# A change to a kernel

A Trainium2 kernel in raw Bass. Each change is traced through the code before it is run; then its result is given, and at the end why.

## The inputs

From the reference program:

~~~python
D_MODEL = 1024
BATCH = 1
SEQ = 512
DEPTH = 2
CTX_LEN = 256
GRID_W = 64
HEAD_DIM = 64
NA_HEADS = 6
NA_KR = 8
NA_KW = 16
NA_QB = 16
NA_SPAN = NA_QB + NA_KW
SWA_HEADS = 6
SWA_KV_HEADS = 2
SWA_WINDOW = 128
SWA_BLOCK = 128
FNET_GROUPS = 4
FNET_GROUP_DIM = 64
NA_WIDTH = NA_HEADS * HEAD_DIM
SWA_WIDTH = SWA_HEADS * HEAD_DIM
SWA_KV_WIDTH = SWA_KV_HEADS * HEAD_DIM
FNET_WIDTH = FNET_GROUPS * FNET_GROUP_DIM
D_MIX = NA_WIDTH + SWA_WIDTH + FNET_WIDTH
D_IN = 3 * NA_WIDTH + SWA_WIDTH + 2 * SWA_KV_WIDTH + FNET_WIDTH
IN_SPLITS = (NA_WIDTH, 2 * NA_WIDTH, 3 * NA_WIDTH, 3 * NA_WIDTH + SWA_WIDTH,
             3 * NA_WIDTH + SWA_WIDTH + SWA_KV_WIDTH, 3 * NA_WIDTH + SWA_WIDTH + 2 * SWA_KV_WIDTH)
D_FF = 256 * ((8 * D_MODEL // 3 + 255) // 256)
N_SUB = 3
N_MOD = 3 * N_SUB
MACARON_WEIGHT = 0.5
ROPE_BASE = 10000.0
RMS_EPS = 1e-6
NEG_INF = -1e30
CHUNK = 64
N_META = 16
EPS = 1e-6
N_EVEN = (DEPTH + 1) // 2
N_ODD = DEPTH // 2
CONV_W = 4
LRU_WIDTH = D_MODEL
def setup_inputs(seed=0):
    out = dict(first_inputs(seed))
    for name, value in second_inputs(seed + 1).items():
        if name != "x":
            out[name + "_2"] = value
    return out
def setup_inputs(seed=0):
    import zlib
    import numpy as np
    out = dict(_drawn_inputs(seed))
    spreads = {}
    factors = {'g_pre': 7.904,
     'g_post': 8.0,
     'na_rpb': 8.0,
     'swa_sink': 8.0,
     'lru_b_a_2': 25.487,
     'lru_b_x_2': 12.716,
     'ssd_d_2': 17.777,
     'odd_norm_2': 2.676,
     'ssd_conv_b_2': 3.334,
     'ssd_norm_2': 3.876}
    for name, (base, spread) in spreads.items():
        noise = np.random.default_rng([zlib.crc32(name.encode()), seed]).standard_normal(out[name].shape)
        drawn = base * np.exp(spread * noise) if base else spread * noise
        out[name] = __import__('jax').numpy.asarray(drawn.astype(out[name].dtype))
    for name, factor in factors.items():
        out[name] = (out[name] * factor).astype(out[name].dtype)
    return out
~~~

## The kernel

This version passes the check below. Parts that the changes do not touch are left out, as marked.

~~~python
from contextlib import ExitStack, contextmanager
import numpy as np
import concourse.bass as bass
from concourse import mybir
F32 = mybir.dt.float32
F32R = mybir.dt.float32r
ALU = mybir.AluOpType
ACT = mybir.ActivationFunctionType
AX_X = mybir.AxisListType.X
P = 128
D = 1024
DT = D // P
SEQ = 512
CTX = 256
META = 16
T1 = SEQ + CTX
T2 = META + SEQ
TOT = META + SEQ + CTX
DEPTH = 2
F_TILES = 22
F_PARTS = [(0, 8), (8, 8), (16, 6)]
N_MOD = 9
HD = 64
GRID_W = 64
NEG = -1e30
EPS = 1e-6
QSCALE = HD ** -0.5
HEADS = 16
XBC_TILES = 12
RPB_W = 2 * GRID_W - 1
PRIME = 4
def columns():
    widths = [
        ("ident", 128), ("ones", 128), ("na_mask", GRID_W), ("swa_mask", 384), ("rope_rot", 128),
        ("four_cos", 128), ("four_sin", 128), ("ssd_mask", 128), ("sb_mask", 128), ("sb_keep", 128),
        ("g_pre", 48), ("g_post", 48), ("b_mod", 144), ("sink", 12), ("cond", 16),
        ("even_norm", 8), ("lru_cw", 32), ("lru_cb", 8), ("lru_ba", 8), ("lru_bx", 8), ("lru_lam", 8),
        ("ssd_cw", 48), ("ssd_cb", 12), ("ssd_d", 8), ("ssd_norm", 8), ("odd_norm", 8), ("final_norm", 8),
        ("dt_bias", 1), ("a_log", 1),
    ]
    at, n = {}, 0
    for name, w in widths:
        at[name] = (n, w)
        n += w
    return at, n
COL, N_COL = columns()
def unit_counts():
    ffn = sum(2 * n + 8 for _, n in F_PARTS)
    return {"ffn": ffn, "proj": 16, "out": 8}
class Chain:
    def __init__(self, eng, sem):
        self.eng, self.sem, self.n, self.off = eng, sem, 0, 0
    def __call__(self, ins):
        self.n += 1
        ins.then_inc(self.sem, 1)
        self.eng.wait_ge(self.sem, self.n + self.off)
    @contextmanager
    def loop(self, i, times, per):
        n = self.n
        self.off = i * per
        yield
        assert self.n == n + per
        self.n, self.off = n + per * times, 0
def build(nc, xT, ctxT, metaT, const, modw, wu, rpb, rope, four, four_c, gatew, out, stop=99):
    NU = wu.shape[0]
    BASE = 16512
    at = [BASE]
    def place(name, shape, dt, offset=None):
        size = 4 * int(np.prod(shape[1:]))
        if offset is None:
            offset = at[0]
            at[0] += (size + 31) // 32 * 32
        return nc.alloc_sbuf_tensor_at(name, shape, dt, offset=offset)
    XT = place("resid", [P, DT, TOT], F32)
    H = place("h_parts", [P, 2, DT, T1], F32R)
    a_arena = at[0]
    at[0] += 49664
    G = place("hidden_parts", [P, 2, DT, T1], F32R, a_arena)
    MODRING = place("mod_ring", [P, 6, 2, DT, P], F32, a_arena)
    QK = place("qk", [P, 10, T1], F32, a_arena)
    VT = place("v_tok", [P, 6, T1], F32, a_arena + 10 * T1 * 4)
    a_y = at[0]
    Y = place("y_acc", [P, DT, T1], F32)
    FC = place("four_dft", [P, 2, 4, SEQ], F32, a_y)
    FCC = place("four_dft_ctx", [P, 2, 2, CTX], F32, a_y + 2 * 4 * SEQ * 4)
    TB = place("na_bias", [P, 2, 16, GRID_W], F32, a_y)
    SB = place("scores", [P, 3, T1 + 8], F32, a_y + 8192)
    PT = place("probs_t", [P, 2, T1], F32, a_y + 8192 + 3 * (T1 + 8) * 4)
    RAW = place("w_raw", [P, 4, DT, P], F32)
    SPL = place("w_parts", [P, 2, 2, DT, P], F32R)
    a_t = at[0]
    at[0] += 20992
    TS = place("silu_gate", [P, 2, T1], F32, a_t + 6144)
    V = place("to_split", [P, 2, T1], F32, a_t)
    ACC = place("sq_sum", [P, T1], F32, a_t + 12288)
    SQ = place("squares", [P, 2, T1], F32, a_t + 6144)
    TN = place("normed", [P, 2, T1], F32, a_t + 6144)
    DG = place("rstd_diag", [P, T1], F32, a_t + 15360)
    FA = place("four_a", [P, 4, T1], F32, a_t + 6144)
    ROPE = place("rope_tab", [P, 2, SEQ], F32, a_y + 20480)
    RT = place("rope_tmp", [P, 2, SEQ], F32, a_t)
    K = place("const", [P, N_COL], F32)
    MODS = place("mods", [P, 144, 2], F32)
    ST = place("stats", [P, 4, 8], F32)
    SM = place("softmax_stats", [P, 3, 4], F32)
    LAM = place("lru_rates", [P, 8, 8], F32)
    PRM = place("primer", [P, 16], F32)
    assert at[0] <= 229344, at[0]
    a_h = BASE + DT * TOT * 4
    a_ht = a_h + 2 * DT * T2 * 4
    H2 = place("h2_parts", [P, 2, DT, T2], F32R, a_h)
    GWX = place("gate_wx", [P, 4, 2, 2, P], F32, a_ht)
    YA = place("lru_y_parts", [P, 2, DT, T2], F32R, a_arena)
    GWA = place("gate_wa", [P, 4, 2, 2, P], F32, a_arena + 2 * DT * T2 * 4)
    LX = place("lru_x", [P, DT, T2], F32, a_y)
    V2 = place("to_split2", [P, 2, T2], F32, a_t)
    PAD = place("conv_in", [P, 2, T2 + 8], F32, a_t + 6144)
    CV = place("conv_out", [P, 2, T2], F32, a_t + 10432)
    GR = place("gate_r", [P, 2, T2], F32, a_t + 6144)
    GI = place("gate_i", [P, 2, T2], F32, a_t + 10368)
    GA = place("gate_decay", [P, 2, T2], F32, a_t + 14592)
    GB = place("gate_sq", [P, T2], F32, a_t + 18816)
    TG = place("silu_g", [P, 2, T2], F32, a_t + 6144)
    TN2 = place("normed2", [P, 2, T2], F32, a_t + 6144)
    SQ2 = place("squares2", [P, 2, T2], F32, a_ht + 8192)
    Z = place("silu_z", [P, DT, T2], F32, a_arena)
    XS = place("ssd_x", [P, DT, T2], F32, a_arena + 16896)
    BC = place("ssd_bc", [P, 4, T2], F32, a_arena + 33792)
    CB = place("ssd_cb", [P, 1360], F32, a_arena + 42240)
    COLS = place("ssd_cols", [P, 3, 5, HEADS], F32, a_arena + 47680)
    XDT = place("ssd_xdt", [P, 5, D], F32, a_y)
    DTR = place("dt_rows", [P, 8, T2], F32, a_y)
    CUM = place("ssd_cum", [P, 1360], F32, a_t + 14656)
    EE = place("ssd_decay", [P, 2, T2], F32, a_t + 6144)
    WW = place("ssd_w", [P, 2, T2], F32, a_t + 10368)
    ACC2 = place("sq_sum2", [P, 2, T2], F32, a_ht)
    DG2 = place("rstd_diag2", [P, T2], F32, a_ht + 4224)
    KK = place("sb_k", [P, DT, T2], F32, a_arena)
    QQ = place("sb_q", [P, DT, SEQ], F32, a_arena + 16896)
    SG = place("sb_silu_g", [P, DT, SEQ], F32, a_arena + 33280)
    VV = place("sb_v", [P, 5, D], F32, a_y)
    V3 = place("to_split3", [P, 2, SEQ], F32, a_y + 20480)
    WA = place("sb_logw", [P, 3, T2], F32, a_t)
    WB = place("sb_sp", [P, 2, T2], F32, a_t + 6336)
    WC = place("sb_cum", [P, 2, T2 + 8], F32, a_t + 10560)
    WT = place("sb_wt", [P, 2, 640], F32, a_t + 14848)
    H3 = place("h3_parts", [P, 2, DT, SEQ], F32R, a_h)
    FIN = place("final", [P, DT, SEQ], F32, a_arena)
    PS = nc.alloc_psum_tensor("psum", [P, 4, 1024], F32)
    PSF = PS[:].rearrange("p a c -> p (a c)")
    def token_psum(u, nt):
        o = (u % 4) * 1024
        return PSF[:, o:o + nt * 2 * P].rearrange("p (t c) -> p t c", c=2 * P)
    def spans(T):
        return [(0, T2 // 2), (T2 // 2, T2)] if T == T2 else [(a, min(T, a + SEQ)) for a in range(0, T, SEQ)]
    def row2(t):
        return t.rearrange("p (a c) -> p a c", a=2)
    def twop(pair):
        return PS[:, pair].rearrange("p (a c) -> p a c", a=2)[:, :, 0:T2 // 2]
    def two(u):
        return twop(u % 4)
    def pad_row(j):
        return row2(PAD[:, j % 2, 3:3 + T2])
    PSO = {0: 0, SEQ: SEQ, T2 // 2: SEQ}
    sems = {}
    def sem(name):
        if name not in sems:
            sems[name] = nc.alloc_semaphore(name)
        return sems[name]
    const_in, x_in, mod_done_all = sem("const_in"), sem("x_in"), sem("mods_ready")
    mod_in = [sem(f"mod_in{s}") for s in range(6)]
    mod_used = sem("mod_used")
    raw_in = [sem(f"raw_in{s}") for s in range(4)]
    w_hi, w_split, unit_done = sem("w_hi"), sem("w_split"), sem("unit_done")
    silu_ready, psum_read = sem("silu_ready"), sem("psum_read")
    v_ready, v_hi, v_split = sem("v_ready"), sem("v_hi"), sem("v_split")
    sq_ready, sq_added, resid_ready = sem("sq_ready"), sem("sq_added"), sem("resid_ready")
    tot_ready, ms_ready, root_ready, diag_ready, rb_ready = (
        sem("tot_ready"), sem("ms_ready"), sem("root_ready"), sem("diag_ready"), sem("rstd_ready"))
    dve_step, act_step = sem("dve_step"), sem("act_step")
    cact_ready, mod_mm, mod_raw = sem("cact_ready"), sem("mod_mm"), sem("mod_raw")
    tab_in = sem("tab_in")
    tb_in = [sem("tb_in0"), sem("tb_in1")]
    rope_rot, rope_done = sem("rope_rot"), sem("rope_done")
    four_a_s, four_ev, four_b_s = sem("four_a"), sem("four_read"), sem("four_b")
    s_mm, s_ctx, s_max, s_exp, s_norm, s_tr, s_trc, s_pv = (
        sem("score_mm"), sem("score_ctx"), sem("score_max"), sem("score_exp"), sem("prob_ready"),
        sem("prob_tr"), sem("prob_tr_read"), sem("pv_done"))
    out_sem = sem("out_done")
    gate_w_in, pad_ready, conv_done, gate_mm, gate_read = (
# ... lines 191 to 204 left out
    def col(name, i=0, n=1, rows=P):
        a, w = COL[name]
        assert i + n <= w
        return K[0:rows, a + i:a + i + n]
    def mod_col(l, m, k, c):
        j = l * 72 + m * 8 + k
        return MODS[:, j, c:c + 1]
    subs = []
    for l in range(DEPTH):
        subs.append(dict(kind="ffn", l=l, s=0, T=T1))
        subs.append(dict(kind="mix", l=l, s=1, T=T1 if l < DEPTH - 1 else SEQ))
        subs.append(dict(kind="ffn", l=l, s=2, T=T1 if l < DEPTH - 1 else SEQ))
    whole = stop > len(subs)
    subs = subs[:stop]
# ... lines 219 to 240 left out
    SSD_TILES = [(128 * i, min(128 * i + 128, T2)) for i in range(5)]
    SSD_OFF = [0, 528, 928, 1200, 1344]
    def chunks(T):
        return [(0, SEQ, 0)] + ([(SEQ, T1, 1)] if T == T1 else [])
    def xt(m, T):
        return XT[:, m, META:META + T]
# ... lines 247 to 269 left out
        return steps
    with nc.Block() as block:
        @block.sync
        def _(sp):
            sp.dma_start(K[:], const).then_inc(const_in, 16)
            sp.dma_start(XT[:, :, META:META + SEQ], xT).then_inc(x_in, 16)
            sp.dma_start(XT[:, :, META + SEQ:TOT], ctxT).then_inc(x_in, 16)
            sp.dma_start(XT[:, :, 0:META], metaT).then_inc(x_in, 16)
            def mod_load(i, s):
                sp.dma_start(MODRING[:, s].rearrange("p a k m -> p (a k m)"),
                             modw[bass.ds(i * 6 + s, 1)].rearrange("a p n -> p (a n)")).then_inc(mod_in[s], 16)
            for s in range(6):
                mod_load(0, s)
            with sp.Fori(1, 12) as i:
                for s in range(6):
                    sp.wait_ge(mod_used, i * 6 + (s - 5))
                    mod_load(i, s)
            def w_load(u, s):
                sp.dma_start(RAW[:, s].rearrange("p k m -> p (k m)"),
                             wu[bass.ds(u, 1)].rearrange("a p n -> p (a n)")).then_inc(raw_in[s], 16)
            for u in range(4):
                w_load(u, u)
            loops = n_units // 4
            with sp.Fori(1, loops) as i:
                for s in range(4):
                    sp.wait_ge(w_split, i * 4 + (s - 3))
                    w_load(i * 4 + s, s)
            for u in range(loops * 4, n_units):
                sp.wait_ge(w_split, u - 3)
                w_load(u, u % 4)
        @block.gpsimd
        def _(pool):
            def low_part(u, s, i=0):
                pool.wait_ge(w_hi, u + 1)
                pool.tensor_tensor(SPL[:, s % 2, 1], RAW[:, s], SPL[:, s % 2, 0].bitcast(F32),
                                   ALU.subtract).then_inc(w_split, 1)
            loops = n_units // 4
            with pool.Fori(0, loops) as i:
                for s in range(4):
                    low_part(i * 4 + s, s)
            for u in range(loops * 4, n_units):
                low_part(u, u % 4)
        @block.scalar
        def _(act):
            step = Chain(act, act_step)
            def high_part(u0, i, j):
                u = u0 + j
                if u >= n_units:
                    return
                act.wait_ge(raw_in[u % 4], (i + (u // 4 + 1)) * 16)
                if u >= 2:
                    act.wait_ge(unit_done, i * 4 + (u - 1))
                act.activation(SPL[:, u % 2, 0], RAW[:, u % 4], ACT.Copy).then_inc(w_hi, 1)
            def split_high(dst, src, e):
                act.wait_ge(v_ready, e + 1)
                act.activation(dst, src, ACT.Copy).then_inc(v_hi, 1)
            def squares(src, T, sq, wait=None):
                for m in range(DT):
                    if wait:
                        act.wait_ge(wait[0], wait[1] + m)
                    act.wait_ge(sq_added, sq + m - 1)
                    act.activation(SQ[:, m % 2, 0:T], src(m), ACT.Square).then_inc(sq_ready, 1)
            def root(q):
                act.wait_ge(ms_ready, q + 1)
                act.activation(ST[:, 1, :], ST[:, 0, :], ACT.Sqrt).then_inc(root_ready, 1)
            def pre_apply(sub, e0, T):
                for k in range(DT):
                    split_high(H[:, 0, k, 0:T], V[:, k % 2, 0:T], e0 + k)
            def ffn(sub, b):
                T = sub["T"]
                u, e, silu, pr = b["u"], b["e"] + 8, b["silu"], b["pr"]
                for part, (f0, nf) in enumerate(F_PARTS):
                    with act.Fori(0, nf // 2) as i:
                        for j in range(4):
                            act.wait_ge(unit_done, i * 4 + (u + j + 1))
                            high_part(u, i, j + 2)
                            if j < 2:
                                act.wait_ge(v_ready, i * 2 + (e + j - 1))
                                act.activation(TS[:, j, 0:T], PS[:, (u + j) % 4, 0:T], ACT.Silu).then_inc(silu_ready, 1)
                            else:
                                split_high(G[:, 0, bass.ds(i * 2 + (j - 2), 1), 0:T].rearrange("p a t -> p (a t)"),
                                           V[:, j - 2, 0:T], i * 2 + (e + j - 2))
                    u += 2 * nf
# ... lines 353 to 357 left out
            def out_units(sub, u, pr, sq, T, accumulate):
                with act.Fori(0, 2) as i:
                    for j in range(4):
                        act.wait_ge(unit_done, i * 4 + (u + j + 1))
                        high_part(u, i, j + 2)
                        if accumulate:
                            act.wait_ge(psum_read, i * 4 + (pr + j + 1))
                            act.wait_ge(sq_added, i * 4 + (sq + j - 1))
                            act.activation(SQ[:, j % 2, 0:T], Y[:, bass.ds(i * 4 + j, 1), 0:T].rearrange("p a t -> p (a t)"),
                                           ACT.Square).then_inc(sq_ready, 1)
            def mix(sub, b):
# ... lines 369 to 375 left out
                for j in range(16):
                    act.wait_ge(unit_done, u + j + 1)
                    high_part(u, 0, j + 2)
                for r in range(4):
                    act.wait_ge(four_a_s, 4 * mx + r + 1)
# ... lines 381 to 385 left out
                def bias_load(h):
                    for hf in range(2):
                        act.dma_start(TB[hf * HD:hf * HD + HD, h % 2, 1:15, :],
                                      rpb[l * 6 + h, :, 1 - hf:15 - hf]).then_inc(tb_in[h % 2], 16)
# ... lines 390 to 393 left out
                N = len(steps)
# ... lines 395 to 423 left out
            def unit_steps(u, n):
                for j in range(n):
                    act.wait_ge(unit_done, u + j + 1)
                    high_part(u, 0, j + 2)
                    yield j
# ... lines 429 to 524 left out
            def xbc_silu(j):
                act.wait_ge(conv_done, 8 + j + 1)
                dst = XS[:, j] if j < 8 else BC[:, j - 8]
                act.activation(dst, CV[:, j % 2], ACT.Silu).then_inc(xbc_ready, 1)
            def odd_layer():
# ... lines 530 to 565 left out
                root(Q2 + 4)
            act.wait_ge(const_in, 16)
            act.activation(PRM[:, 13:14], col("ones"), ACT.Copy).then_inc(pad_ready, PRIME)
            for i, s in enumerate((silu_ready, v_hi, sq_ready)):
                act.activation(PRM[:, i:i + 1], col("ones"), ACT.Copy).then_inc(s, PRIME)
            act.activation(PRM[:, 12:13], col("ones"), ACT.Copy).then_inc(s_exp, PRIME)
            act.activation(PRM[:, 3:4], col("ones"), ACT.Copy).then_inc(s_ctx, PRIME)
            act.activation(PRM[:, 4:5], col("ones"), ACT.Copy).then_inc(s_trc, PRIME)
            act.activation(col("cond", 0, 16), col("cond", 0, 16), ACT.Silu).then_inc(cact_ready, 1)
            act.wait_ge(x_in, 48)
            high_part(0, 0, 0)
            high_part(0, 0, 1)
            T_prev = None
            for idx, sub in enumerate(subs):
                b = sub["in"]
                T = sub["T"]
                if idx == 0:
                    squares(lambda m: xt(m, T1), T1, b["sq"])
                root(b["q"])
                pre_apply(sub, b["e"], T1 if sub["kind"] == "mix" else T)
                if sub["kind"] == "ffn":
                    ffn(sub, b)
                else:
                    mix(sub, b)
                root(b["q"] + 1)
                if idx == len(subs) - 1 and whole:
                    squares(lambda m: XT[:, m, 0:T2], T2, b["sq"] + 16, wait=(resid_ready, b["xr"] + 1))
                else:
# ... lines 594 to 598 left out
        def _(dve):
            step = Chain(dve, dve_step)
            def add_squares(T, sq):
                for m in range(DT):
                    add_square(T, sq + m, m == 0)
            def add_square(T, sq, first):
                dve.wait_ge(sq_ready, sq + 1)
                dve.wait_ge(sq_added, sq)
                if first:
                    dve.tensor_copy(ACC[:, 0:T], SQ[:, 0, 0:T]).then_inc(sq_added, 1)
                else:
                    dve.tensor_tensor(ACC[:, 0:T], ACC[:, 0:T], SQ[:, (sq - PRIME) % 2, 0:T], ALU.add).then_inc(sq_added, 1)
            def rstd(q, un, T, width=D, DG=DG):
                R, nt = (P, T // P) if T % P == 0 else (88, 6)
                dve.wait_ge(tot_ready, q + 1)
                dve.tensor_scalar(ST[0:R, 0, 0:nt], PS[0:R, (un + 2) % 4, 0:nt], 1.0 / width, EPS,
                                  ALU.mult, ALU.add).then_inc(ms_ready, 1)
                dve.wait_ge(root_ready, q + 1)
                step(dve.reciprocal(ST[0:R, 2, 0:nt], ST[0:R, 1, 0:nt]))
                dve.tensor_tensor(DG[0:R, 0:R * nt].rearrange("p (j c) -> p j c", j=nt),
                                  col("ident", 0, R, R).unsqueeze(1).broadcast_to([R, nt, R]),
                                  ST[0:R, 2, 0:nt].unsqueeze(2).broadcast_to([R, nt, R]), ALU.mult).then_inc(diag_ready, 1)
            def low_split(dst, src, hi, e):
                dve.wait_ge(v_hi, e + 1)
                dve.wait_ge(v_ready, e + 1)
                dve.tensor_tensor(dst, src, hi.bitcast(F32), ALU.subtract).then_inc(v_split, 1)
            def v_free(e):
                dve.wait_ge(v_hi, e - 1)
                dve.wait_ge(v_split, e - 1)
# ... lines 628 to 658 left out
            def out_units(sub, u, pr, sq, T, first, accumulate):
                if accumulate:
                    step(dve.memset(ACC[:, 0:T], 0.0))
                dve.wait_ge(psum_read, pr)
                with dve.Fori(0, 2) as i:
                    for j in range(4):
                        y = Y[:, bass.ds(i * 4 + j, 1), 0:T].rearrange("p a t -> p (a t)")
                        ps = PS[:, (u + j) % 4, 0:T]
                        dve.wait_ge(unit_done, i * 4 + (u + j + 1))
# ... lines 668 to 675 left out
            def ffn(sub, b):
                T = sub["T"]
# ... lines 678 to 695 left out
            def mix(sub, b):
# ... lines 697 to 722 left out
                N = len(steps)
# ... lines 724 to 769 left out
            def pre_plain(q, un, T, gain, e):
                rstd(q, un, T)
                dve.wait_ge(rb_ready, q + 1)
                for k in range(DT + 1):
                    if k < DT:
                        v_free(e + k)
                        step(dve.tensor_tensor(TN2[:, k % 2], XT[:, k, 0:T2], PS[:, (un + 3) % 4, 0:T2], ALU.mult))
                        dve.tensor_scalar(V2[:, k % 2], TN2[:, k % 2], col(gain, k), None, ALU.mult).then_inc(v_ready, 1)
                    if k > 0:
                        low_split(H2[:, 1, k - 1], V2[:, (k - 1) % 2], H2[:, 0, k - 1], e + k - 1)
            def softplus(x, ax, ex, s_, s2, p_, exp_sem, n_):
                dve.wait_ge(exp_sem, n_)
                step(dve.tensor_scalar(ax, ex, 2.0, None, ALU.add))
                step(dve.reciprocal(s_, ax))
                step(dve.tensor_tensor(s_, s_, ex, ALU.mult))
                step(dve.tensor_tensor(s2, s_, s_, ALU.mult))
                step(dve.tensor_scalar(p_, s2, 1.0 / 15, None, ALU.mult))
                for n in (13, 11, 9, 7, 5, 3):
                    step(dve.scalar_tensor_tensor(p_, p_, 1.0 / n, s2, ALU.add, ALU.mult))
                step(dve.scalar_tensor_tensor(p_, p_, 1.0, s_, ALU.add, ALU.mult))
                step(dve.tensor_scalar(x, x, 0.0, None, ALU.max))
                step(dve.scalar_tensor_tensor(x, p_, 2.0, x, ALU.mult, ALU.add))
            def conv(dst, j, c, cw, cb, m):
                dve.wait_ge(pad_ready, PRIME + c + 1)
                row = PAD[:, j % 2]
                step(dve.tensor_scalar(dst, row[:, 0:T2], cw(m, 0), cb(m), ALU.mult, ALU.add))
                for tap in range(1, 4):
                    ins = dve.scalar_tensor_tensor(dst, row[:, tap:tap + T2], cw(m, tap), dst, ALU.mult, ALU.add)
                    if tap < 3:
                        step(ins)
                ins.then_inc(conv_done, 1)
                dve.wait_ge(conv_done, c + 1)
            def even_layer():
# ... lines 803 to 854 left out
                    step(dve.tensor_tensor_scan(CUM[R16, o:o + w], col("ones", 0, w, HEADS), DTR[R16, 1, a:z], 0.0, ALU.mult, ALU.add))
                    if z < T2:
                        step(dve.tensor_tensor_scan(CUM[R16, o + w:o + T2 - a], col("ones", 0, 1, HEADS).broadcast_to([HEADS, T2 - z]),
                                                    DTR[R16, 1, z:T2], 0.0, ALU.mult, ALU.add))
# ... lines 859 to 872 left out
                for i, (a, z) in enumerate(SSD_TILES):
                    dve.wait_ge(xdt_mm, i + 1)
                    R = z - a
# ... lines 876 to 878 left out
                def mask(s_):
                    i = s_ % 5
                    a, z = SSD_TILES[i]
                    dve.wait_ge(bc_mm, s_ + 1)
                    if s_ >= 2:
                        dve.wait_ge(w_ready, s_ - 1)
                    dve.tensor_tensor(EE[0:z - a, s_ % 2, 0:z - a], PS[0:z - a, s_ % 2, 0:z - a],
                                      col("ssd_mask", 0, z - a, z - a), ALU.add).then_inc(masked, 1)
                for s_ in range(-1, 80):
# ... lines 888 to 893 left out
                    R = z - a
# ... lines 895 to 1007 left out
            def sb_out(m, e):
                dve.wait_ge(sb_pv, 8 * m + 8)
                dve.wait_ge(silu_ready, SI2 + 24)
                v_free(e + m)
                dve.tensor_tensor(V3[:, m % 2], PS[:, 3, 0:SEQ], SG[:, m], ALU.mult).then_inc(v_ready, 1)
                low_split(H3[:, 1, m], V3[:, m % 2], H3[:, 0, m], e + m)
            for i, s in enumerate((psum_read, v_ready, v_split, sq_added, resid_ready, s_max, s_norm)):
                dve.memset(PRM[:, 5 + i:6 + i], 0.0).then_inc(s, PRIME)
            for s in (psum_read, v_ready, v_split, sq_added, resid_ready, s_max, s_norm):
                dve.wait_ge(s, PRIME)
            step(dve.memset(ST[:], 1.0))
            add_squares(T1, PRIME)
            dve.wait_ge(mod_mm, 1)
            dve.wait_ge(const_in, 16)
            step(dve.tensor_tensor(MODS[:], PS[:, 0, 0:288].rearrange("p (a c) -> p a c", c=2),
                                   col("b_mod", 0, 144).unsqueeze(2).broadcast_to([P, 144, 2]), ALU.add))
            for l in range(DEPTH):
                for s in range(3):
                    j = l * 72 + (3 * s + 1) * 8
                    g = (l * 3 + s) * 8
                    dve.scalar_tensor_tensor(MODS[:, j:j + 8], MODS[:, j:j + 8], 1.0,
                                             col("g_pre", g, 8).unsqueeze(2).broadcast_to([P, 8, 2]), ALU.add, ALU.mult)
                    j += 8
                    step(dve.scalar_tensor_tensor(MODS[:, j:j + 8], MODS[:, j:j + 8], 1.0 if s == 1 else 0.5,
                                                  col("g_post", g, 8).unsqueeze(2).broadcast_to([P, 8, 2]), ALU.mult, ALU.mult))
            for sub in subs:
# ... lines 1034 to 1046 left out
        def _(pe):
            last = [(None, 0)] * 4
            def stat(q, sq, un, T, ACC=ACC, DG=DG, rb=None):
                rb = (un + 3) % 4 if rb is None else rb % 4
                R, nt = (P, T // P) if T % P == 0 else (88, 6)
                pe.wait_ge(sq_added, sq)
                for j in range(nt):
                    ins = pe.matmul(PS[0:R, (un + 2) % 4, j:j + 1], ACC[:, j * R:j * R + R], col("ones"), start=True, stop=True)
                ins.then_inc(tot_ready, 1)
                pe.wait_ge(diag_ready, q + 1)
                for a in range(0, T, SEQ):
                    z = min(T, a + SEQ)
                    ins = pe.matmul(PS[:, rb, a:z], col("ones", 0, P, R), DG[0:R, a:z], start=True, stop=True)
                ins.then_inc(rb_ready, 1)
            def unit(u, i, j, src, T, KT, wait, ready=None, cap=DT, t0=0):
# ... lines 1062 to 1073 left out
            def token_units(u, src, tiles):
                pe.wait_ge(w_split, u + 2)
                for t, (tok, _) in enumerate(tiles):
                    o = (u % 4) * 1024 + t * 2 * P
                    for k in range(DT):
                        for n_, (xp, wp) in enumerate(((0, 0), (0, 1), (1, 0))):
                            ins = pe.matmul(PSF[:, o:o + 2 * P].rearrange("p (a c) -> p a c", a=2),
                                            src[:, xp, k, tok:tok + P], SPL[:, :, wp, k],
                                            start=k == 0 and n_ == 0, stop=k == DT - 1 and n_ == 2)
                ins.then_inc(unit_done, 2)
            def out_units(u, pr, src, T, KT, entry, ready, cap=DT):
                with pe.Fori(0, 2) as i:
                    for j in range(4):
                        unit(u, i, j, src, T, KT, [entry[j], (psum_read, i * 4 + (pr + j - 3))],
                             ready=ready if j == 0 else None, cap=cap)
            def ffn(sub, b):
                T = sub["T"]
                u, e, silu, pr = b["u"], b["e"] + 8, b["silu"], b["pr"]
                entry = [(psum_read, pr)] * 4
                for part, (f0, nf) in enumerate(F_PARTS):
                    with pe.Fori(0, nf // 2) as i:
                        for j in range(4):
                            free = (silu_ready, i * 2 + (silu + j - 1)) if j < 2 else (v_ready, i * 2 + (e + j - 3))
# ... lines 1097 to 1105 left out
            def mix(sub, b):
# ... lines 1107 to 1115 left out
                for r in range(4):
                    pe.matmul(PS[:, r, 0:SEQ], col("rope_rot", 0, P), QK[:, 6 + r, 0:SEQ], start=True, stop=True)\
                      .then_inc(rope_rot, 1)
                pe.wait_ge(tab_in, 48 * (mx + 1))
# ... lines 1120 to 1141 left out
                N = len(steps)
                def scores(i):
                    st, a = steps[i], a0 + i
                    pe.wait_ge(s_max, a - 1)
                    pe.wait_ge(s_ctx, a - 1)
                    q = QK[st["rows"], st["q"], st["t"] * P:st["t"] * P + P]
                    if st["lat"]:
                        k0, k1 = st["lat"]
                        pe.matmul(PS[:, a % 2, 0:k1 - k0], q, QK[st["rows"], st["k"], k0:k1], start=True, stop=True)
                    pe.matmul(PS[:, a % 2, SEQ:T1], q, QK[st["rows"], st["k"], SEQ:T1], start=True, stop=True).then_inc(s_mm, 1)
                def values(i):
                    st, a = steps[i], a0 + i
                    if i == 0 or steps[i - 1]["last"]:
                        pe.wait_ge(v_ready, e + st["ot"])
                    pe.wait_ge(s_trc, a + 1)
                    o = PS[st["rows"], 3, st["t"] * P:st["t"] * P + P]
                    nt = len(st["tt"])
                    for x, tt in enumerate(st["tt"]):
                        ins = pe.matmul(o, VT[:, tt, st["vcol"]:st["vcol"] + HD], PT[:, a % 2, x * P:x * P + P],
                                        start=x == 0, stop=x == nt - 1)
                    ins.then_inc(s_pv, 1)
# ... lines 1163 to 1179 left out
            def loop_units(u, times, src, T, entry, free, ready=None, t0=0):
                with pe.Fori(0, times) as i:
                    for j in range(4):
                        unit(u, i, j, src, T, DT, [entry[j], (free[0], i * 4 + (free[1] + j - 3))],
                             ready=ready if j == 0 else None, t0=t0)
            def even_layer():
# ... lines 1186 to 1232 left out
                def decay(s_):
                    h, i = s_ // 5, s_ % 5
                    a, z = SSD_TILES[i]
                    if s_ % 40 == 0:
                        pe.wait_ge(cb_read, 5 * (h // 8) + 5)
                    if s_ >= 2:
                        pe.wait_ge(e_ready, s_ - 1)
                    sel = col("ident", h, 1, HEADS).broadcast_to([HEADS, P])
                    for b0 in range(0, T2 - a, SEQ):
                        b1 = min(T2 - a, b0 + SEQ)
                        ins = pe.matmul(PS[:, s_ % 2, b0:b1], sel, CUM[0:HEADS, SSD_OFF[i] + b0:SSD_OFF[i] + b1], start=True, stop=True)
                    ins.then_inc(bc_mm, 1)
                for g in range(2):
                    for i, (a, z) in enumerate(SSD_TILES):
# ... lines 1247 to 1251 left out
                        for b0 in range(a, T2, SEQ):
                            b1 = min(T2, b0 + SEQ)
                            ins = pe.matmul(PS[0:z - a, c % 2, b0 - a:b1 - a], BC[:, g, a:z], BC[:, 2 + g, b0:b1], start=True, stop=True)
                        ins.then_inc(cb_mm, 1)
                    decay(40 * g)
# ... lines 1257 to 1275 left out
            def odd_layer():
# ... lines 1277 to 1292 left out
                def scores(a):
                    h, i = a // 4, a % 4
                    rows = slice((h % 2) * HD, (h % 2) * HD + HD)
                    x = META + P * (i + 1)
                    if a >= 2:
                        pe.wait_ge(logw_ready, a - 1)
                    for b0 in range(0, x, SEQ):
                        b1 = min(x, b0 + SEQ)
                        ins = pe.matmul(PS[:, a % 2, b0:b1], QQ[rows, h // 2, i * P:i * P + P], KK[rows, h // 2, b0:b1], start=True, stop=True)
                    ins.then_inc(z_mm, 1)
                scores(0)
                scores(1)
                for a in range(65):
                    if a + 2 < 64:
                        scores(a + 2)
                    if a < 64:
                        i = a % 4
                        pe.wait_ge(weight_ready, a + 1)
                        if a >= 1:
                            pe.wait_ge(wt_read, a)
                        pe.transpose(PS[0:META, 2, 0:P], WA[:, a % 3, 0:META], col("ident", 0, P))
                        for t in range(i + 1):
                            ins = pe.transpose(PS[:, 2, P + t * P:2 * P + t * P], WA[:, a % 3, META + t * P:META + t * P + P], col("ident", 0, P))
                        ins.then_inc(wt_mm, 1)
                    if a >= 1:
# ... lines 1318 to 1324 left out
                        o = PS[rows, 3, i * P:i * P + P]
                        pe.matmul(o, VV[0:META, 0, h * HD:h * HD + HD], WT[0:META, c % 2, 0:P], start=True, stop=False)
                        for t in range(i + 1):
                            ins = pe.matmul(o, VV[:, t + 1, h * HD:h * HD + HD], WT[:, c % 2, P + t * P:2 * P + t * P], start=False, stop=t == i)
                        ins.then_inc(sb_pv, 1)
                pe.wait_ge(wt_read, 64)
                pe.wait_ge(logw_ready, 64)
                u += 32
                loop_units(u, 2, H3, SEQ, [(v_ready, e + 8)] * 4, (resid_ready, XR2 + 8), ready=e)
                stat(Q2 + 4, SQB + 32, u + 8, SEQ)
            pe.wait_ge(const_in, 16)
            for s in (s_mm, s_tr, s_pv):
                pe.matmul(PS[0:1, 3, 0:1], col("ones"), col("ones"), start=True, stop=True).then_inc(s, PRIME)
            pe.wait_ge(cact_ready, 1)
            with pe.Fori(0, 12) as i:
                for s in range(6):
                    pe.wait_ge(mod_in[s], i * 16 + 16)
                    for a in range(2):
                        for k in range(DT):
                            ins = pe.matmul(PS[:, 0, bass.ds(i * 24 + (s * 4 + a * 2), 2)], MODRING[:, s, a, k],
                                            col("cond", 2 * k, 2), start=k == 0, stop=k == DT - 1)
                    ins.then_inc(mod_used, 1)
            pe.matmul(PS[0:1, 3, 0:1], col("ones"), col("ones"), start=True, stop=True).then_inc(mod_mm, 1)
            for idx, sub in enumerate(subs):
                b = sub["in"]
                T = sub["T"]
                Tp = T1 if sub["kind"] == "mix" else T
                stat(b["q"], b["sq"] + 8, b["u"], Tp)
                if sub["kind"] == "ffn":
                    ffn(sub, b)
                    un = b["u"] + 68
                else:
# ... lines 1357 to 1362 left out
        @block.sync
        def _(sp):
            for m in range(DT):
                if whole:
                    sp.wait_ge(final_ready, m + 1)
                    sp.dma_start(out[:, m], FIN[:, m]).then_inc(out_sem, 16)
                else:
                    sp.wait_ge(resid_ready, end["xr"])
                    sp.dma_start(out[:, m], XT[:, m, META:META + SEQ]).then_inc(out_sem, 16)
            sp.wait_ge(out_sem, 16 * DT)
def feat(a):
    a = np.asarray(a).reshape(-1, P)
    return a.T
def constants(i):
    K = np.zeros((P, N_COL), np.float32)
    def put(name, a):
        o, w = COL[name]
        K[:a.shape[0], o:o + w] = a
    p = np.arange(P)
    put("ident", np.eye(P))
    put("ones", np.ones((P, P)))
    c = p % GRID_W
    kc = np.arange(GRID_W)[None, :]
    ws = np.clip(c - 8, 0, GRID_W - 16)[:, None]
    put("na_mask", np.where((kc >= ws) & (kc < ws + 16), 0.0, NEG))
    rel = np.arange(384)[None, :] - P - p[:, None]
    put("swa_mask", np.where(np.abs(rel) <= 128, 0.0, NEG))
    rot = np.zeros((P, P))
    for m in range(P):
        if m % 32 < 16:
            rot[m + 16, m] = -1.0
        else:
            rot[m - 16, m] = 1.0
    put("rope_rot", rot)
    d = p % HD
    same = (p[:, None] // HD) == (p[None, :] // HD)
    ang = 2 * np.pi * ((d[:, None] * d[None, :]) % HD) / HD
    put("four_cos", np.where(same, np.cos(ang), 0.0))
    put("four_sin", np.where(same, -np.sin(ang), 0.0))
    put("ssd_mask", np.where(p[None, :] < p[:, None], NEG, 0.0))
    put("sb_mask", np.where(p[None, :] >= p[:, None], NEG, 0.0))
    put("sb_keep", np.where(p[None, :] < p[:, None], 1.0, 0.0))
    put("g_pre", feat(i["g_pre"]))
    put("g_post", feat(i["g_post"]))
    put("b_mod", feat(i["b_mod"]))
    put("sink", np.broadcast_to(i["swa_sink"].reshape(1, 12), (P, 12)))
    for name, key in (("even_norm", "even_norm_2"), ("lru_cw", "lru_conv_w_2"), ("lru_cb", "lru_conv_b_2"),
                      ("lru_ba", "lru_b_a_2"), ("lru_bx", "lru_b_x_2"), ("lru_lam", "lru_lambda_2"),
                      ("ssd_cw", "ssd_conv_w_2"), ("ssd_cb", "ssd_conv_b_2"), ("ssd_norm", "ssd_norm_2"),
                      ("odd_norm", "odd_norm_2"), ("final_norm", "final_norm_2")):
        put(name, feat(i[key]))
    put("ssd_d", feat(np.repeat(i["ssd_d_2"].reshape(-1), HD)))
    put("dt_bias", i["ssd_dt_bias_2"].reshape(HEADS, 1))
    put("a_log", i["ssd_a_log_2"].reshape(HEADS, 1))
    put("cond", np.stack([i["c"].reshape(DT, P), i["c_ctx"].reshape(DT, P)], 1).reshape(16, P).T)
    return K
def dft(n):
    a = 2 * np.pi * ((np.arange(n)[:, None] * np.arange(n)[None, :]) % n) / n
    t = np.stack([np.cos(a), np.sin(a)]) / np.sqrt(n * HD)
    return np.ascontiguousarray(t.reshape(2, n // P, P, n).transpose(2, 0, 1, 3)).astype(np.float32)
def rope_tables():
    p = np.arange(P) % HD
    t = np.arange(SEQ)
    inv = np.float32(10000.0) ** (-(np.arange(16, dtype=np.float32)) / np.float32(16))
    pos = np.where(p[:, None] < 32, t[None, :] // GRID_W, t[None, :] % GRID_W).astype(np.float32)
    ang = pos * inv[p % 16][:, None].astype(np.float32)
    return np.stack([np.cos(ang), np.sin(ang)], 1).astype(np.float32)
def units_of(w):
    k, m = w.shape[0] // P, w.shape[1] // P
    u = np.zeros((m, P, DT, P), np.float32)
    u[:, :, :k] = w.reshape(k, P, m, P).transpose(2, 1, 0, 3)
    return u
def unit_stream(i):
    us = []
    def ffn(l, s):
        w1, w2 = i["w_ffn_in"][l, s], i["w_ffn_out"][l, s]
        gate, up = units_of(w1[:, :F_TILES * P]), units_of(w1[:, F_TILES * P:])
        for f0, nf in F_PARTS:
            for f in range(f0, f0 + nf, 2):
                us.extend([gate[f:f + 2], up[f:f + 2]])
            us.append(units_of(w2[f0 * P:(f0 + nf) * P]))
    for l in range(DEPTH):
        ffn(l, 0)
        w = i["w_in"][l]
        pair = np.concatenate([np.arange(h * HD, h * HD + HD) for h in (0, 3, 1, 4, 2, 5)])
        us.append(units_of(w[:, 0:768]))
        us.append(units_of(w[:, 1152:1536][:, pair]))
        us.append(units_of(w[:, 1536:1664]))
        us.append(units_of(w[:, 768:1152]))
        us.append(units_of(w[:, 1664:1792]))
        us.append(units_of(w[:, 1792:2048]))
        wo = i["w_out"][l]
        us.append(units_of(np.concatenate([wo[0:384], wo[384:768][pair], wo[768:]])))
        ffn(l, 1)
    w = i["even_w_in_2"][0]
    us.append(units_of(w[:, 0:2 * D]))
    us.append(units_of(i["even_w_out_2"][0][0:D]))
    dt = np.zeros((D, P), np.float32)
    dt[:, 0:HEADS] = w[:, 4608:4624]
    us.append(units_of(dt))
    us.append(units_of(w[:, 3072:4608]))
    us.append(units_of(w[:, 2048:3072]))
    us.append(units_of(i["even_w_out_2"][0][D:2 * D]))
    w = i["odd_w_in_2"][0]
    q, k, v, g = (units_of(w[:, n * D:n * D + D]) for n in range(4))
    us.extend([k[0:1], v, k[1:8], q, g])
    us.append(units_of(i["odd_w_out_2"][0]))
    us.append(us[0][0:2])
    return np.concatenate(us).reshape(-1, P, D)
def tiles_of(a):
    return np.ascontiguousarray(a.T.reshape(DT, P, -1).transpose(1, 0, 2))
STOP = 99
def kernel(**inputs):
    import concourse.bacc as bacc
    from concourse.bass_utils import run_bass_kernel_spmd
    i = inputs
    rpb = np.zeros((DEPTH * 6, 15, RPB_W), np.float32)
    rpb[..., 48:79] = i["na_rpb"].reshape(DEPTH * 6, 15, 31)
    off = np.arange(GRID_W)[None, :] - np.arange(GRID_W)[:, None] + GRID_W - 1
    rpb = np.ascontiguousarray(rpb[:, :, off].transpose(0, 2, 1, 3))
    arrays = {
        "xT": tiles_of(i["x"][0]), "ctxT": tiles_of(i["ctx"][0]), "metaT": tiles_of(i["meta_2"]),
        "const": constants(i),
        "modw": np.ascontiguousarray(i["w_mod"].reshape(DEPTH, DT, P, 36, 2, P).transpose(0, 3, 2, 4, 1, 5)).reshape(72, P, 2 * D),
        "wu": unit_stream(i), "rpb": rpb, "rope": rope_tables(), "four": dft(SEQ), "four_c": dft(CTX),
        "gatew": np.ascontiguousarray(np.stack([i["lru_w_a_2"][0], i["lru_w_x_2"][0]]).reshape(
            2, 4, 2, P, 2, P).transpose(3, 0, 1, 2, 4, 5)),
    }
    nc = bacc.Bacc("TRN2", target_bir_lowering=False, num_devices=1)
    args = {k: nc.dram_tensor(k + "_dram", v.shape, F32, kind="ExternalInput").ap() for k, v in arrays.items()}
    out = nc.dram_tensor("out_dram", (P, DT, SEQ), F32, kind="ExternalOutput").ap()
    build(nc, **args, out=out, stop=STOP)
    r = run_bass_kernel_spmd(nc, [{k + "_dram": v for k, v in arrays.items()}], core_ids=[0])
    o = r.results[0]["out_dram"]
    return np.ascontiguousarray(o.transpose(2, 1, 0)).reshape(1, SEQ, D)
~~~

## The check

Each version is built for the chip and then run in the instruction-level simulator with its race detector on. The run must end, and the outputs must be finite and agree with the reference within bounds. A version can fail by a data race, a semaphore race, a deadlock, NaN or inf, wrong values, a read of memory that it has not written, or a refusal by the build. The simulator fills memory that was never written with NaN and refuses most reads of bytes that still belong to an earlier tile.

## Change 1, to the kernel above

~~~diff
--- before.py
+++ after.py
@@ -29,6 +29,7 @@
 XBC_TILES = 12
 RPB_W = 2 * GRID_W - 1
 PRIME = 4
+MOD_CHUNKS = DEPTH * N_MOD * D // SEQ
 def columns():
     widths = [
         ("ident", 128), ("ones", 128), ("na_mask", GRID_W), ("swa_mask", 384), ("rope_rot", 128),
@@ -76,7 +77,7 @@
     a_arena = at[0]
     at[0] += 49664
     G = place("hidden_parts", [P, 2, DT, T1], F32R, a_arena)
-    MODRING = place("mod_ring", [P, 6, 2, DT, P], F32, a_arena)
+    MODRING = place("mod_ring", [P, 3, DT, SEQ], F32, a_arena)
     QK = place("qk", [P, 10, T1], F32, a_arena)
     VT = place("v_tok", [P, 6, T1], F32, a_arena + 10 * T1 * 4)
     a_y = at[0]
@@ -97,6 +98,7 @@
     TN = place("normed", [P, 2, T1], F32, a_t + 6144)
     DG = place("rstd_diag", [P, T1], F32, a_t + 15360)
     FA = place("four_a", [P, 4, T1], F32, a_t + 6144)
+    MROW = place("mod_rows", [P, 3, SEQ], F32, a_t)
     ROPE = place("rope_tab", [P, 2, SEQ], F32, a_y + 20480)
     RT = place("rope_tmp", [P, 2, SEQ], F32, a_t)
     K = place("const", [P, N_COL], F32)
@@ -167,8 +169,8 @@
         if name not in sems:
             sems[name] = nc.alloc_semaphore(name)
         return sems[name]
-    const_in, x_in, mod_done_all = sem("const_in"), sem("x_in"), sem("mods_ready")
-    mod_in = [sem(f"mod_in{s}") for s in range(6)]
+    const_in, x_in = sem("const_in"), sem("x_in")
+    mod_in = [sem(f"mod_in{s}") for s in range(3)]
     mod_used = sem("mod_used")
     raw_in = [sem(f"raw_in{s}") for s in range(4)]
     w_hi, w_split, unit_done = sem("w_hi"), sem("w_split"), sem("unit_done")
@@ -178,7 +180,7 @@
     tot_ready, ms_ready, root_ready, diag_ready, rb_ready = (
         sem("tot_ready"), sem("ms_ready"), sem("root_ready"), sem("diag_ready"), sem("rstd_ready"))
     dve_step, act_step = sem("dve_step"), sem("act_step")
-    cact_ready, mod_mm, mod_raw = sem("cact_ready"), sem("mod_mm"), sem("mod_raw")
+    cact_ready, mod_row, mod_tr = sem("cact_ready"), sem("mod_row_read"), sem("mod_transposed")
     tab_in = sem("tab_in")
     tb_in = [sem("tb_in0"), sem("tb_in1")]
     rope_rot, rope_done = sem("rope_rot"), sem("rope_done")
@@ -276,13 +278,13 @@
             sp.dma_start(XT[:, :, META + SEQ:TOT], ctxT).then_inc(x_in, 16)
             sp.dma_start(XT[:, :, 0:META], metaT).then_inc(x_in, 16)
             def mod_load(i, s):
-                sp.dma_start(MODRING[:, s].rearrange("p a k m -> p (a k m)"),
-                             modw[bass.ds(i * 6 + s, 1)].rearrange("a p n -> p (a n)")).then_inc(mod_in[s], 16)
-            for s in range(6):
+                sp.dma_start(MODRING[:, s].rearrange("p k m -> p (k m)"),
+                             modw[bass.ds(i * 3 + s, 1)].rearrange("a p n -> p (a n)")).then_inc(mod_in[s], 16)
+            for s in range(3):
                 mod_load(0, s)
-            with sp.Fori(1, 12) as i:
-                for s in range(6):
-                    sp.wait_ge(mod_used, i * 6 + (s - 5))
+            with sp.Fori(1, MOD_CHUNKS // 3) as i:
+                for s in range(3):
+                    sp.wait_ge(mod_used, i * 3 + (s - 2))
                     mod_load(i, s)
             def w_load(u, s):
                 sp.dma_start(RAW[:, s].rearrange("p k m -> p (k m)"),
@@ -573,14 +575,13 @@
             act.activation(PRM[:, 4:5], col("ones"), ACT.Copy).then_inc(s_trc, PRIME)
             act.activation(col("cond", 0, 16), col("cond", 0, 16), ACT.Silu).then_inc(cact_ready, 1)
             act.wait_ge(x_in, 48)
-            high_part(0, 0, 0)
-            high_part(0, 0, 1)
-            T_prev = None
             for idx, sub in enumerate(subs):
                 b = sub["in"]
                 T = sub["T"]
                 if idx == 0:
                     squares(lambda m: xt(m, T1), T1, b["sq"])
+                    high_part(0, 0, 0)
+                    high_part(0, 0, 1)
                 root(b["q"])
                 pre_apply(sub, b["e"], T1 if sub["kind"] == "mix" else T)
                 if sub["kind"] == "ffn":
@@ -1017,9 +1018,14 @@
                 dve.wait_ge(s, PRIME)
             step(dve.memset(ST[:], 1.0))
             add_squares(T1, PRIME)
-            dve.wait_ge(mod_mm, 1)
+            with dve.Fori(0, MOD_CHUNKS // 3) as i:
+                for s in range(3):
+                    dve.wait_ge(mod_used, i * 3 + (s + 1))
+                    dve.wait_ge(mod_tr, i * 3 + (s + 1))
+                    dve.tensor_copy(MROW[0:2, s], PS[0:2, s, 0:SEQ]).then_inc(mod_row, 1)
+            dve.wait_ge(mod_tr, MOD_CHUNKS + 3)
             dve.wait_ge(const_in, 16)
-            step(dve.tensor_tensor(MODS[:], PS[:, 0, 0:288].rearrange("p (a c) -> p a c", c=2),
+            step(dve.tensor_tensor(MODS[:], PS[:, 3, 0:288].rearrange("p (a c) -> p a c", c=2),
                                    col("b_mod", 0, 144).unsqueeze(2).broadcast_to([P, 144, 2]), ALU.add))
             for l in range(DEPTH):
                 for s in range(3):
@@ -1336,15 +1342,25 @@
             for s in (s_mm, s_tr, s_pv):
                 pe.matmul(PS[0:1, 3, 0:1], col("ones"), col("ones"), start=True, stop=True).then_inc(s, PRIME)
             pe.wait_ge(cact_ready, 1)
-            with pe.Fori(0, 12) as i:
-                for s in range(6):
-                    pe.wait_ge(mod_in[s], i * 16 + 16)
-                    for a in range(2):
-                        for k in range(DT):
-                            ins = pe.matmul(PS[:, 0, bass.ds(i * 24 + (s * 4 + a * 2), 2)], MODRING[:, s, a, k],
-                                            col("cond", 2 * k, 2), start=k == 0, stop=k == DT - 1)
-                    ins.then_inc(mod_used, 1)
-            pe.matmul(PS[0:1, 3, 0:1], col("ones"), col("ones"), start=True, stop=True).then_inc(mod_mm, 1)
+            pe.matmul(PS[0:1, 3, 0:1], col("ones"), col("ones"), start=True, stop=True).then_inc(mod_tr, 3)
+            def mod_rows(i, s):
+                pe.wait_ge(mod_in[s], i * 16 + 16)
+                for k in range(DT):
+                    ins = pe.matmul(PS[0:2, s, 0:SEQ], col("cond", 2 * k, 2), MODRING[:, s, k], start=k == 0, stop=k == DT - 1)
+                ins.then_inc(mod_used, 1)
+            def mod_cols(i, s):
+                pe.wait_ge(mod_row, i * 3 + (s + 1))
+                for t in range(4):
+                    ins = pe.matmul(PS[:, 3, bass.ds(i * 24 + (s * 8 + 2 * t), 2)], MROW[0:2, s, t * P:t * P + P],
+                                    col("ident", 0, 2, 2), start=True, stop=True)
+                ins.then_inc(mod_tr, 1)
+            with pe.Fori(0, MOD_CHUNKS // 3) as i:
+                mod_rows(i, 0)
+                mod_rows(i, 1)
+                mod_cols(i, 0)
+                mod_rows(i, 2)
+                mod_cols(i, 1)
+                mod_cols(i, 2)
             for idx, sub in enumerate(subs):
                 b = sub["in"]
                 T = sub["T"]
@@ -1483,7 +1499,8 @@
     arrays = {
         "xT": tiles_of(i["x"][0]), "ctxT": tiles_of(i["ctx"][0]), "metaT": tiles_of(i["meta_2"]),
         "const": constants(i),
-        "modw": np.ascontiguousarray(i["w_mod"].reshape(DEPTH, DT, P, 36, 2, P).transpose(0, 3, 2, 4, 1, 5)).reshape(72, P, 2 * D),
+        "modw": np.ascontiguousarray(i["w_mod"].reshape(DEPTH, DT, P, -1, SEQ).transpose(0, 3, 2, 1, 4)).reshape(
+            MOD_CHUNKS, P, DT * SEQ),
         "wu": unit_stream(i), "rpb": rpb, "rope": rope_tables(), "four": dft(SEQ), "four_c": dft(CTX),
         "gatew": np.ascontiguousarray(np.stack([i["lru_w_a_2"][0], i["lru_w_x_2"][0]]).reshape(
             2, 4, 2, P, 2, P).transpose(3, 0, 1, 2, 4, 5)),
~~~

### Trace

1. The diff in order.
 - `MOD_CHUNKS = DEPTH * N_MOD * D // SEQ` = 2·9·1024/512 = 36.
 - `MODRING` goes from [P,6,2,DT,P] to [P,3,DT,SEQ] at `a_arena`.
 - `MROW` [P,3,SEQ] is new at `a_t`.
 - `mod_in` drops to three semaphores. `mod_mm`, `mod_raw`, `mod_done_all` go; `mod_row`, `mod_tr` come.
 - SP: three slots, `Fori(1, 12)`, wait `i*3+(s-2)`.
 - ACT: the two `high_part` calls move behind the first `squares`; `T_prev` goes.
 - DVE: a loop copies PS pairs 0..2 to `MROW`; the `MODS` read moves from pair 0 to pair 3.
 - PE: primer on `mod_tr` (+3), `mod_rows` into pairs 0..2, `mod_cols` into pair 3.
 - Host: `modw` is relaid as (36, P, 4096).

2. Space. `MODRING` was 6·2·8·128·4 = 49152 bytes and is 3·8·512·4 = 49152, inside the 49664 reserved. `MROW` is 3·512·4 = 6144 bytes at `a_t`; it ends exactly where `SQ` and `TS` begin (`a_t + 6144`). It shares bytes with `V`, `RT`, `V2` and `WA`. The arena total does not change, because both have explicit offsets.

3. Host layout. `w_mod` has 9216 columns per layer, so `-1` resolves to 18. The transpose gives (l, chunk, p, k, m), with input feature k·128+p. Row c = l·18+cc of `modw` therefore holds output columns 512·cc to 512·cc+511, and within a partition k is outer, as `MODRING[:, s]` expects. The DMA moves 8·512 = 4096 values per partition on both sides.

4. SP ring by hand. Chunk c = 3i+s reuses the slot of c−3. i=1, s=0: wait `mod_used` ≥ 1, the increment of chunk 0. i=6, s=1 (c=19): wait 17, chunk 16 done. i=11, s=2 (c=35): wait 33, chunk 32 done. PE waits `mod_in[s]` ≥ 16(i+1). Can two loads of one slot be in flight and mix their counts? No: load c waits for `mod_used`, which PE raises only after its own `mod_in` wait for c−3.

5. `mod_rows` operands. Stationary `col("cond", 2*k, 2)` is [128,2], moving `MODRING[:, s, k]` is [128,512], output [2,512]. It is 512 fp32 at the start of pair s, hence one bank (banks 0, 2, 4). `cond` column 2k+c is feature tile k of vector c, so rows 0 and 1 are the two conditions. The accumulation starts at k=0 and nothing else touches that bank between k=0 and k=7.

6. `mod_cols` operands. Stationary `MROW[0:2, s, t*P:t*P+P]` is [2,128], moving `col("ident",0,2,2)` is the 2×2 identity, output [128,2], which is the wanted transpose. Both start at partition 0. The column is 24i+8s+2t = 8c+2t, so j = 4c+t; c=0,t=0 gives 0, c=17,t=3 gives j=71, c=18,t=0 gives j=72, c=35,t=3 gives columns 286..287. All 288 columns are written, and the order is that of `mod_col` (l·72+m·8+k). Each is a single `start=True, stop=True` product, so clearing the bank's written bits does not harm data already there, as the Trainium skill's PSUM page states (bits, not data).

7. Does a copy into `MROW` run over columns PE still reads? DVE at chunk c waits `mod_tr` ≥ c+1. The primer gives 3, so c=0,1,2 pass. c=3 wants 4: 3 plus `mod_cols(0,0)`. c=19 wants 20: 3 plus 17, chunks 0..16 done. c=35 wants 36: chunks 0..32 done. That is exactly c−3. The increments all come from PE, whose matmuls complete in program order, so no other increment can meet these waits.

8. Does `mod_rows` overwrite a pair DVE is still reading? `mod_rows(i, s)` at trip i follows `mod_cols(i-1, 2)`, which waited `mod_row` ≥ 3i, so all three earlier copies are complete. Within a trip the pairs differ. While DVE copies bank 2s, PE writes another row bank or bank 6, so no bank is shared.

9. Read side: DVE waits `mod_used` ≥ c+1 before copying, and it is attached to the k=7 matmul. `mod_cols` waits `mod_row` ≥ c+1 before reading `MROW`. First trip on PE: rows 0, rows 1, cols 0 (needs copy 0, which needs rows 0 and the primer), rows 2, cols 1, cols 2. No cycle. Last trip has the same shape.

10. Could DVE reach its loop too late and block? It first runs `add_squares(T1, PRIME)`, which needs ACT's squares. ACT waits for `x_in` 48 and for `sq_added`, neither of which needs PE or the weight units. Moving `high_part(0,0,0)` and `(0,0,1)` later only delays `w_hi`; units 0 and 1 have no `unit_done` wait, and SP finishes the mod loads through PE and DVE alone. Order of `w_hi` increments is unchanged.

11. `MODS` read. DVE waits `mod_tr` ≥ 39 = 3+36, all columns present, then reads `PS[:, 3, 0:288]`. PE meanwhile goes to `stat` for the first sub with `un` taken as 0 (its definition is left out): totals go to pair 2, bank 4. Last DVE read of bank 4 was chunk 35, which `mod_cols(11,2)` awaited through `mod_row` ≥ 36. Different bank from the `MODS` read.

12. Does `stat` then write pair 3 while `MODS` is being formed? The broadcast matmul to `rb` = pair 3 sits behind `pe.wait_ge(diag_ready, q + 1)`. `diag_ready` comes from `rstd`, after the `MODS` instruction wrapped in `step`, which waits for completion. `diag_ready` is in no printed primer list, so this closes.

13. First writes over reused bytes. `V` over `MROW`: written by DVE after `mod_tr` ≥ 39, so PE's last read is done. `G` over `MODRING`: ACT and DVE write it only after later `v_ready` values, behind the same wait. `mod_cols(11,2)` follows every `mod_rows`. This replaces the removed `mod_mm` wait.

14. The primer matmul writes `PS[0:1,3,0:1]`; the chunk-0 column overwrites it later on the same engine in order. `K` is covered for PE by `const_in` and `cact_ready`. `T_prev` or the dropped semaphores might appear in left-out lines; no printed line reads them, and this is not guessed at.

15. Numerics: the products stay fp32, with an exact-style identity product added; the sum over k has the same order. `MODS` gets equivalent values.

16. Weighing. No fault was found. The riskiest new access is the `MROW` slot reuse, closed by `dve.wait_ge(mod_tr, i * 3 + (s + 1))` with the primer of 3; next is pair 3, closed by the `diag_ready` wait. The version is expected to pass, with residual doubt for the left-out lines.

Verdict before the run: it passes the check (chance of passing: 91 in 100).

### Result

The version passed the check.

## Why change 1 passed

A near version deadlocked:

~~~text
DeadlockException: Deadlock detected!
simulate(): machine quiescent with 18 timeline(s) still parked — deadlock:
  core 0 I-229: parked on SemWait { wait: SyncWait { sync_type: semaphore, id: 110, ant_name: Some("w_hi"), wait_mode: sem_ge_reg, wait_value: None, wait_reg: Some("Pool_tmp_226") }, receive_overhead_ns: 35 }
  core 0 I-25939: parked on SemWait { wait: SyncWait { sync_type: semaphore, id: 105, ant_name: Some("mod_used"), wait_mode: sem_ge_reg, wait_value: None, wait_reg: Some("SP_tmp_132") }, receive_overhead_ns: 0 }
[cut]
~~~

From that version to this one:

~~~diff
--- before.py
+++ after.py
@@ -576,7 +576,4 @@
             act.activation(col("cond", 0, 16), col("cond", 0, 16), ACT.Silu).then_inc(cact_ready, 1)
             act.wait_ge(x_in, 48)
-            high_part(0, 0, 0)
-            high_part(0, 0, 1)
-            T_prev = None
             for idx, sub in enumerate(subs):
                 b = sub["in"]
@@ -584,4 +581,6 @@
                 if idx == 0:
                     squares(lambda m: xt(m, T1), T1, b["sq"])
+                    high_part(0, 0, 0)
+                    high_part(0, 0, 1)
                 root(b["q"])
                 pre_apply(sub, b["e"], T1 if sub["kind"] == "mix" else T)
@@ -1353,6 +1352,6 @@
                 pe.wait_ge(mod_row, i * 3 + (s + 1))
                 for t in range(4):
-                    ins = pe.transpose(PS[:, 3, bass.ds(i * 24 + (s * 8 + 2 * t), 2)], MROW[0:2, s, t * P:t * P + P],
-                                       col("ident", 0, 2, 2))
+                    ins = pe.matmul(PS[:, 3, bass.ds(i * 24 + (s * 8 + 2 * t), 2)], MROW[0:2, s, t * P:t * P + P],
+                                    col("ident", 0, 2, 2), start=True, stop=True)
                 ins.then_inc(mod_tr, 1)
             with pe.Fori(0, MOD_CHUNKS // 3) as i:
~~~

The easiest place to break was the start-up order on the Activation engine. The change makes PE depend on DVE: `mod_cols` waits `mod_row`, raised in a DVE loop behind `add_squares(T1, PRIME)`, which needs the Activation `squares`.

In the near version `high_part(0, 0, 0)` stands before `squares` and waits `raw_in[0]` ≥ 16. SP issues `w_load` only after its whole mod loop. PE finishes `mod_rows(0, 0)` and `mod_rows(0, 1)`, so `mod_used` is 2, then stops at `mod_row` ≥ 1. SP's third loop wait wants 3. DVE wants `sq_ready` ≥ 5 and the primer gave 4. The cycle is SP, PE, DVE, Activation, SP.

The message shows SP parked on `mod_used` and Pool on `w_hi`, the victim of the missing `high_part`; the DVE, PE and Activation waits are cut and are read from the code. The original kernel had the early `high_part` safely, because its PE mod loop waited only on `mod_in`.

Here `squares(...)` comes first and waits for `x_in` and `sq_added` only, so the chain drains. The rule, from the code, is in-order waits per engine. The change from `pe.transpose` to `pe.matmul` lies behind the blocked wait and does not explain the deadlock.

On a chip. No chip run of this version is shown, and a pass in the simulator leaves that open.

The trace in hindsight. The forecast was right. Step 10 decided it: it asked whether DVE reaches its loop and found that `squares` needs neither PE nor weight units.

Step 10 has two false phrases. "only delays `w_hi`": the move also takes the `raw_in` wait from in front of `squares`, and without it the near version hangs. "SP finishes the mod loads through PE and DVE alone": DVE first needs the Activation squares through `sq_ready`.

Step 9's "No cycle" covers PE and DVE only; step 10 adds the Activation part. The recounted waits of steps 4, 7, 8 and 11 hold. Step 11 took `un` as 0, and step 14 left unseen uses of removed names open; the build and run settle the latter for the simulator.

To carry over. When a change makes an early PE loop wait on DVE, follow the waits through every engine in program order, including an Activation wait for a load that SP issues only after that loop's loads.
